# A change to a kernel

A Trainium2 kernel in raw Bass. Each change is traced through the code before it is run; then its result is given, and at the end why.

## The inputs

From the reference program:

~~~python
D_MODEL = 2048
BATCH = 1
SEQ = 512
DEPTH = 1
D_MIX = D_MODEL
N_MIXERS = 4
D_GROUP = D_MIX // N_MIXERS
HEAD_DIM = 128
N_HEADS = D_GROUP // HEAD_DIM
CHUNK = 128
CONV_WIDTH = 3
POOL_WINDOWS = (2, 4, 8, 16)
N_POOL = len(POOL_WINDOWS)
D_IN_PROJ = D_GROUP + 2 * D_GROUP + 3 * D_GROUP + D_GROUP
N_EXPERT_GROUPS = 4
EXPERTS_PER_GROUP = 8
N_EXPERTS = N_EXPERT_GROUPS * EXPERTS_PER_GROUP
TOP_K = 2
D_EXPERT = 768
MOE_BLOCK = 128
EPS = 1e-6
kernel_name = "hybrid_fourier_sgu_conv_pool_hmoe_encoder"
_drawn_inputs = setup_inputs
def setup_inputs(seed: int = 0) -> dict:
    key = jax.random.key(seed)
    ks = jax.random.split(key, 20)
    f32 = jnp.float32
    L = DEPTH
    def nrm(k, shape, scale):
        return jax.random.normal(k, shape, f32) * scale
    return {
        "x": nrm(ks[0], (BATCH, SEQ, D_MODEL), 1.0),
        "mix_norm": 1.0 + nrm(ks[1], (L, D_MODEL), 0.02),
        "w_in": nrm(ks[2], (L, D_MODEL, D_IN_PROJ), D_MODEL ** -0.5),
        "w_fourier": nrm(ks[3], (L, D_GROUP, D_GROUP), D_GROUP ** -0.5),
        "w_spatial": nrm(ks[4], (L, N_HEADS, CHUNK, CHUNK), CHUNK ** -0.5),
        "b_spatial": 1.0 + nrm(ks[5], (L, N_HEADS, CHUNK), 0.1),
        "conv_w": nrm(ks[6], (L, CONV_WIDTH, D_GROUP), CONV_WIDTH ** -0.5),
        "w_pool": nrm(ks[7], (L, N_POOL, HEAD_DIM, HEAD_DIM), HEAD_DIM ** -0.5),
        "pool_scale": 1.0 + nrm(ks[8], (L, D_GROUP), 0.1),
        "out_norm": 1.0 + nrm(ks[9], (L, N_MIXERS, D_GROUP), 0.02),
        "w_out": nrm(ks[10], (L, D_MIX, D_MODEL), D_MIX ** -0.5),
        "ffn_norm": 1.0 + nrm(ks[11], (L, D_MODEL), 0.02),
        "w_group": nrm(ks[12], (L, D_MODEL, N_EXPERT_GROUPS), D_MODEL ** -0.5),
        "b_group": nrm(ks[13], (L, N_EXPERT_GROUPS), 0.01),
        "w_router": nrm(ks[14], (L, D_MODEL, N_EXPERTS), D_MODEL ** -0.5),
        "b_router": nrm(ks[15], (L, N_EXPERTS), 0.01),
        "w_gate": nrm(ks[16], (L, N_EXPERTS, D_MODEL, D_EXPERT), D_MODEL ** -0.5),
        "w_up": nrm(ks[17], (L, N_EXPERTS, D_MODEL, D_EXPERT), D_MODEL ** -0.5),
        "w_down": nrm(ks[18], (L, N_EXPERTS, D_EXPERT, D_MODEL), D_EXPERT ** -0.5),
        "final_norm": 1.0 + nrm(ks[19], (D_MODEL,), 0.02),
    }
def setup_inputs(seed=0):
    import zlib
    import numpy as np
    out = dict(_drawn_inputs(seed))
    spreads = {}
    factors = {'ffn_norm': 2.684, 'b_group': 5.406, 'b_router': 6.74, 'final_norm': 2.912}
    for name, (base, spread) in spreads.items():
        noise = np.random.default_rng([zlib.crc32(name.encode()), seed]).standard_normal(out[name].shape)
        drawn = base * np.exp(spread * noise) if base else spread * noise
        out[name] = __import__('jax').numpy.asarray(drawn.astype(out[name].dtype))
    for name, factor in factors.items():
        out[name] = (out[name] * factor).astype(out[name].dtype)
    return out
~~~

## The kernel

This version passes the check below. Parts that the changes do not touch are left out, as marked.

~~~python
from contextlib import ExitStack
import concourse.bass as bass
import numpy as np
from concourse import mybir
F32 = mybir.dt.float32
I32 = mybir.dt.int32
U32 = mybir.dt.uint32
ALU = mybir.AluOpType
ACT = mybir.ActivationFunctionType
AX = mybir.AxisListType
P = 128
T = 512
D = 2048
DG = 512
HD = 128
NH = DG // HD
NT = T // P
KT = D // P
DIN = 7 * DG
NCH = DIN // DG
EPS = 1e-6
WINDOWS = (2, 4, 8, 16)
PAD = 8
POOLW = T + 2 * PAD
G = 4
EG = 8
E = G * EG
DE = 768
HF = DE // 2
FT = DE // P
SLOTS = 64
NSPLIT = T // SLOTS - 1
OVER = 2 * T // SLOTS
NA = 2 * NT
BIG = 1e30
QK = 4
NQ = KT // QK
GUS = 2 * NQ
DS = 4
C_MIX, C_OUT, C_SCALE, C_CONV, NCOL = 0, KT, 2 * KT, 2 * KT + NH, 2 * KT + NH + 3 * NH
def build(nc, x, mix_norm, w_in, w_fourier, w_spatial, b_spatial, conv_w, w_pool, pool_scale, out_norm,
          w_out, ffn_norm, w_group, b_group, w_router, b_router, w_gate, w_up, w_down, final_norm,
          dft_seq, dft_head, edge_scale, out):
    ctx = ExitStack()
    with ctx:
        def sem(name):
            return ctx.enter_context(nc.semaphore(name))
        KB = 256
        arena = ctx.enter_context(nc.sbuf_tensor("arena", [P, 53200], F32))
        ps = ctx.enter_context(nc.psum_tensor("banks", [P, 8, 512], F32))
        h2_dram = nc.dram_tensor("h2_rows", (T, D), F32).ap()
        def at(off, *dims):
            n = int(np.prod(dims))
            v = arena[:, off:off + n]
            if len(dims) == 2:
                v = v.rearrange("p (a b) -> p a b", a=dims[0])
            if len(dims) == 3:
                v = v.rearrange("p (a b c) -> p a b c", a=dims[0], b=dims[1])
            if len(dims) == 4:
                v = v.rearrange("p (a b c d) -> p a b c d", a=dims[0], b=dims[1], c=dims[2])
            return v
        X, H, W0, W1, Z, DFT, CD, SM = (k * KB for k in (0, 32, 64, 96, 128, 184, 200, 201))
        x_sb = at(X, NT, D)
        hT = at(H, KT, T)
        yT = at(H, KT, T)
        wbuf = [at(W0, KT, DG), at(W1, KT, DG)]
        zT = at(Z, NCH * NH, T)
        rows = at(Z + 27 * T, P)
# ... lines 69 to 71 left out
        wf = at(X, NH, DG)
        ab = at(X + 8 * KB, NT, NH, 2 * HD)
        vq = at(X + 24 * KB, NH, NT, HD)
        fT = at(Z, NH, T)
        rstd = at(Z + 16 * T, NH, T)
# ... lines 77 to 94 left out
        before = at(o, P); o += P
# ... lines 96 to 105 left out
        thr = at(o, NSPLIT); o += NSPLIT
        nums = at(o, OVER); o += OVER
        asg = at(o, NT, 2, 2); o += NA * 2
        slot = at(o, NT, 2); o += NA
        gidx = [at(o + k, 1).bitcast(U32) for k in (0, 1)]; o += 2
        held = at(o, 2); o += 2
        held_next = at(o, 2); o += 2
        over_f = at(o, OVER + 1); o += OVER + 1
        over_i = at(o, OVER + 1).bitcast(I32); o += OVER + 1
        assert o <= 53200, o
        ffn_row = at(188 * KB, D)
        h2 = [at(W0, D), at(W0 + 8 * KB, D)]
        h2T = at(W0 + 16 * KB, KT, P)
        gu = [at(Z + s * 12 * KB, QK, DE) for s in range(5)] + [at(H, QK, DE), at(H + 12 * KB, QK, DE),
                                                               at(W0, QK, DE)]
        hg = [at(H + 24 * KB, D), at(188 * KB, D)]
        junk2 = [at(196 * KB, 512), at(198 * KB, 512)]
        pick = at(196 * KB, NA, P)
        yb = at(W0 + 12 * KB, D)
        back = at(W0 + 20 * KB, T)
        tokens = at(W0 + 22 * KB, T)
        hTe = at(W0 + 24 * KB, KT, SLOTS)
        aT = at(W0 + 28 * KB, HF // P, P)
        act = at(W0 + 28 * KB + HF, HF)
        wd = [at(W1 + s * 8 * KB, D) for s in range(DS)]
        final_row = at(H, D)
        junk3 = [at(Z + t * 8 * KB, D) for t in range(NT)]
        o = W1 + 24 * KB
        lg = at(o, NT, G + E); o += NT * (G + E)
        prod = at(o, NT, G, EG); o += NT * E
        both = at(o, NT, 2, E); o += NT * 2 * E
        full = at(o, 2, NT, E); o += 2 * NT * E
        A = at(o, NT, E); o += NT * E
        tot = at(o, NT, E); o += NT * E
        Q = at(o, NT, E); o += NT * E
        t1 = at(o, NT, E); o += NT * E
        les = at(o, NT, EG); o += NT * EG
        les2 = at(o, NT, EG); o += NT * EG
        r8 = at(o, NT, EG); o += NT * EG
        oh = at(o, 2, NT, EG); o += 2 * NT * EG
        ohg = at(o, NT, G); o += NT * G
        lgm = at(o, NT, G); o += NT * G
        r4 = at(o, NT, G); o += NT * G
        v4 = at(o, 12, NT); o += 12 * NT
        extra = at(o, E); o += E
        over_end = at(o, E); o += E
        over_v = at(o, E); o += E
        assert o <= Z, (o, Z)
        split_cmp = at(W0 + 24 * KB, E, NSPLIT)
        id_cmp = at(W0 + 26 * KB, OVER, E)
        zero32 = at(W0 + 28 * KB, E)
        def yb_half(b, c):
            return yb[b * SLOTS:(b + 1) * SLOTS, c * (D // 2):(c + 1) * (D // 2)].rearrange("p (a b) -> p a b", a=2)
        win_v = w_in[0].rearrange("(k p) n -> p k n", p=P)
        wout_v = w_out[0].rearrange("(k p) n -> p k n", p=P)
        wg_v = w_gate[0].rearrange("e (p k) n -> e p k n", k=KT)
        wu_v = w_up[0].rearrange("e (p k) n -> e p k n", k=KT)
        wdn_v = w_down[0].rearrange("e (k p) n -> e p k n", p=P)
        x_v = x[0].rearrange("(t p) n -> p t n", p=P)
        out_v = out[0].rearrange("(t p) n -> p t n", p=P)
        x_landed = [sem(f"x_landed{t}") for t in range(NT)]
        rows_landed = sem("rows_landed")
        dft_landed = sem("dft_landed")
        router_landed = sem("router_landed")
        mixw_landed = sem("mixw_landed")
        w_landed = [sem("w_landed0"), sem("w_landed1")]
        x_back = sem("x_back")
        ffn_landed = sem("ffn_landed")
        final_landed = sem("final_landed")
        gu_landed = [sem(f"gu_landed{s}") for s in range(GUS)]
        wd_landed = [sem(f"wd_landed{s}") for s in range(DS)]
        consts = sem("consts")
        cols_ps, cols_ready = sem("cols_ps"), sem("cols_ready")
        x_sq, x_rms, x_rinv, xn_ready = sem("x_sq"), sem("x_rms"), sem("x_rinv"), sem("xn_ready")
        ht_ps, ht_stored = sem("ht_ps"), sem("ht_stored")
        z_ps, z_stored = sem("z_ps"), sem("z_stored")
        v_gelu, u_gelu = sem("v_gelu"), sem("u_gelu")
        ab_ps, ab_stored = sem("ab_ps"), sem("ab_stored")
        vq_ps, vq_stored = sem("vq_ps"), sem("vq_stored")
        ws_ps, ws_stored = sem("ws_ps"), sem("ws_stored")
        ft_ps, ft_stored = sem("ft_ps"), sem("ft_stored")
        mix_ps, mix_stored = sem("mix_ps"), sem("mix_stored")
        pooled, pool_ps, pool_stored = sem("pooled"), sem("pool_ps"), sem("pool_stored")
        conv_stored = sem("conv_stored")
        yf_ps, yf_stored = sem("yf_ps"), sem("yf_stored")
        sq_ready, ms_ps, rms_ready, y_normed = sem("sq_ready"), sem("ms_ps"), sem("rms_ready"), sem("y_normed")
        xo_ps, x2_stored = sem("xo_ps"), sem("x2_stored")
        x2_sq, x2_sum, x2_rms, x2_rinv = sem("x2_sq"), sem("x2_sum"), sem("x2_rms"), sem("x2_rinv")
        h2_ready = sem("h2_ready")
        h2_saved = [sem("h2_saved0"), sem("h2_saved1")]
        h2t_ps, h2t_act, h2t_dve = sem("h2t_ps"), sem("h2t_act"), sem("h2t_dve")
        logits_ps = sem("logits_ps")
        exp_in, exp_out, routed, counted = sem("exp_in"), sem("exp_out"), sem("routed"), sem("counted")
        pick_ready, plan_ps, plan_read, idx_ready = sem("pick_ready"), sem("plan_ps"), sem("plan_read"), sem("idx_ready")
        slots_shifted = sem("slots_shifted")
        rows_gathered = [sem("rows_gathered0"), sem("rows_gathered1")]
        hte_ps, hte_ready = sem("hte_ps"), sem("hte_ready")
        gu_used = [sem(f"gu_used{s}") for s in range(GUS)]
        silu_ready, act_ready = sem("silu_ready"), sem("act_ready")
        at_ps, at_ready = sem("at_ps"), sem("at_ready")
        wd_used = [sem(f"wd_used{s}") for s in range(DS)]
        tokens_ready, plan_kept = sem("tokens_ready"), sem("plan_kept")
        yb_act, yb_dve, back_ready = sem("yb_act"), sem("yb_dve"), sem("back_ready")
        comb_ps, comb_added = sem("comb_ps"), sem("comb_added")
        f_sq, f_rms, f_rinv, out_ready = sem("f_sq"), sem("f_rms"), sem("f_rinv"), sem("out_ready")
        out_saved = sem("out_saved")
        dve_done = sem("dve_done")
        turns = sem("turns")
        Z_FREE = 8
        OUT_TILES = NT * 4
        MIX_TILES = KT
        block = ctx.enter_context(nc.Block())
        @block.sync
        def _(sp):
            for t in range(NT):
                sp.dma_start(x_sb[:, t, :], x_v[:, t, :]).then_inc(x_landed[t], 16)
            for b in (0, 1):
                sp.dma_start(wbuf[b], win_v[:, :, b * DG:(b + 1) * DG]).then_inc(w_landed[b], 16)
            with sp.Fori(1, 3) as i:
                for b in (0, 1):
                    sp.wait_ge(z_ps, i * 8 + (4 * b - 4))
# ... lines 227 to 240 left out
            sp.dma_start(wbuf[1], wout_v[:, :, DG:2 * DG]).then_inc(w_landed[1], 16)
            sp.dma_start(ffn_row, ffn_norm.to_broadcast([P, D])).then_inc(ffn_landed, 16)
            def gate_up(e, s):
                src = (wg_v, wu_v)[s % 2]
                q = s // 2
                sp.dma_start(gu[s], src[e, :, q * QK:(q + 1) * QK, :]).then_inc(gu_landed[s], 16)
            for s in range(4):
                gate_up(0, s)
            sp.wait_ge(xo_ps, 4)
            sp.dma_start(wbuf[0], wout_v[:, :, 2 * DG:3 * DG]).then_inc(w_landed[0], 16)
            gate_up(0, 4)
            sp.wait_ge(xo_ps, 8)
            sp.dma_start(wbuf[1], wout_v[:, :, 3 * DG:4 * DG]).then_inc(w_landed[1], 16)
            for t in range(NT):
                sp.wait_ge(h2_ready, t + 1)
                sp.dma_start(h2_dram[t * P:(t + 1) * P, :], h2[t % 2]).then_inc(h2_saved[t % 2], 16)
            sp.wait_ge(xo_ps, OUT_TILES)
            gate_up(0, 5)
            gate_up(0, 6)
            def down(expert, k, s):
                sp.dma_start(wd[s], wdn_v[expert, :, k, :]).then_inc(wd_landed[s], 16)
            for k in range(DS - 1):
                down(0, k, k)
            sp.wait_ge(h2t_ps, 16)
            for b in (0, 1):
                sp.wait_ge(h2_saved[b], 32)
            gate_up(0, 7)
            sp.wait_ge(pick_ready, 1)
            down(0, DS - 1, DS - 1)
            def weights(e, expert, i, b, first=0):
                for s in range(GUS if not first else 0):
                    sp.wait_ge(gu_used[s], e)
                    gate_up(expert, s)
                for k in range(first, FT):
                    c = FT * b + k
                    if isinstance(i, int) and c < DS:
                        continue
                    sp.wait_ge(wd_used[c % DS], i * 3 + c // DS)
                    down(expert, k, c % DS)
            weights(0, 0, 0, 0, first=DS)
            weights(1, 1, 0, 1)
            with sp.Fori(1, E // 2) as i:
                for b in (0, 1):
                    weights(i * 2 + b, i * 2 + b, i, b)
            sp.wait_ge(counted, 1)
            n_over = sp.value_load(over_i[0:1, OVER:OVER + 1], min_val=0, max_val=OVER)
            with sp.If(n_over > 0):
                with sp.Fori(0, OVER // 2) as j:
                    for b in (0, 1):
                        expert = sp.value_load(over_i[0:1, bass.ds(j * 2 + b, 1)], min_val=0, max_val=E - 1)
                        weights(j * 2 + (E + b), expert, j + E // 2, b)
                sp.wait_ge(gu_used[5], E + OVER)
            sp.wait_ge(gu_used[5], E)
            sp.dma_start(final_row, final_norm.rearrange("(a n) -> a n", a=1).to_broadcast([P, D])).then_inc(final_landed, 16)
            for t in range(NT):
                sp.wait_ge(out_ready, t + 1)
                sp.dma_start(out_v[:, t, :], x_sb[:, t, :]).then_inc(out_saved, 16)
            sp.wait_ge(out_saved, 16 * NT)
        @block.gpsimd
        def _(pool):
            n = 0
            def made(ins):
                nonlocal n
                n += 1
                ins.then_inc(consts, 1)
                pool.wait_ge(consts, n)
# ... lines 307 to 320 left out
            made(g.iota(thr, [[SLOTS, NSPLIT]], SLOTS, 0, allow_small_or_imprecise_dtypes=True))
            made(g.iota(nums, [[1, OVER]], 0, 0, allow_small_or_imprecise_dtypes=True))
            made(g.iota(asg[:, :, :, 0], [[P, NT], [0, 2]], 0, 1, allow_small_or_imprecise_dtypes=True))
            pool.wait_ge(logits_ps, NT)
            g.iota(tokens, [[1, T]], 0, 0, allow_small_or_imprecise_dtypes=True).then_inc(tokens_ready, 1)
            def gather(e, b, first=False):
                pool.wait_ge(idx_ready, e + 1)
                if not first:
                    pool.wait_ge(hte_ps, e - 1)
                pool.sem_inc(turns, 1)
                g.indirect_dma_start(out=hg[b][0:SLOTS], out_offset=None, in_=h2_dram,
                                     in_offset=bass.IndirectOffsetOnAxis(ap=gidx[b][0:SLOTS], axis=0))\
                    .then_inc(rows_gathered[b], 16)
            for b in (0, 1):
                pool.wait_ge(h2_saved[b], 32)
            gather(0, 0, first=True)
            gather(1, 1, first=True)
            with pool.Fori(0, E // 2) as i:
                for b in (0, 1):
                    gather(i * 2 + (b + 2), b)
            n_over = pool.value_load(over_i[0:1, OVER:OVER + 1], min_val=0, max_val=OVER)
            with pool.If(n_over > 0):
                with pool.Fori(E // 2, (E + OVER) // 2) as i:
                    for b in (0, 1):
                        gather(i * 2 + (b + 2), b)
                for b in (0, 1):
                    pool.wait_ge(rows_gathered[b], 16 * ((E + OVER) // 2 + 1))
            for b in (0, 1):
                pool.wait_ge(rows_gathered[b], 16 * (E // 2 + 1))
        @block.scalar
        def _(ae):
# ... lines 352 to 368 left out
            ae.dma_start(wr[:, :, G:], w_router[0].rearrange("(p k) n -> p k n", k=KT)).then_inc(router_landed, 16)
            ae.dma_start(bias36[:, 0:G], b_group.to_broadcast([P, G])).then_inc(router_landed, 16)
            ae.dma_start(bias36[:, G:], b_router.to_broadcast([P, E])).then_inc(router_landed, 16)
            ae.sem_inc(z_stored, Z_FREE)
            def store_z(nth, dst, bank):
                ae.wait_ge(z_ps, nth)
                a.activation(dst, ps[:, bank, :], ACT.Copy).then_inc(z_stored, 1)
            with ae.Fori(0, 3) as i:
                for j in range(8):
                    store_z(i * 8 + (j + 1), zT[:, bass.ds(i * 8 + j, 1), :].rearrange("p a b -> p (a b)"), j)
# ... lines 379 to 391 left out
            def squares(group, done, count):
                ae.wait_ge(done, count)
                if group_order.index(group):
                    ae.wait_ge(ms_ps, group_order.index(group))
                for m in range(NH):
                    a.activation(sq[:, m, :], yT[:, group * NH + m, :], ACT.Square).then_inc(sq_ready, 1)
            group_order = [2, 3, 1, 0]
            def rms(nth):
                ae.wait_ge(ms_ps, nth + 1)
                a.activation(rstd[:, nth, :], ps[:, 4 + nth, :], ACT.Sqrt, bias=eps).then_inc(rms_ready, 1)
# ... lines 402 to 419 left out
            def store_h2t(t):
                for q in (0, 1):
                    ae.wait_ge(h2t_ps, 4 * t + q + 1)
                    if t:
                        ae.wait_ge(logits_ps, t)
                    a.activation(h2T[:, 4 * q:4 * q + 4, :].rearrange("p a b -> p (a b)"), ps[:, 4 + q, :], ACT.Copy)\
                        .then_inc(h2t_act, 1)
# ... lines 427 to 440 left out
            store_h2t(NT - 1)
            ae.wait_ge(exp_in, 1)
            a.activation(lgm, lgm, ACT.Exp).then_inc(exp_out, 1)
            ae.wait_ge(exp_in, 2)
            a.activation(v4[:, 5, :], v4[:, 5, :], ACT.Exp).then_inc(exp_out, 1)
            def store_rows_T(e):
                ae.wait_ge(hte_ps, e + 1)
                a.activation(hTe.rearrange("p (a b) c -> p a (b c)", a=2), ps[:, 2:4, :], ACT.Copy).then_inc(hte_ready, 1)
            def store_down(i, b):
                c = FT * b + FT - 1
                ae.wait_ge(wd_used[c % DS], i * 3 + (c // DS + 1))
                a.activation(yb_half(b, b), ps[b * SLOTS:(b + 1) * SLOTS, 6:8, :], ACT.Copy).then_inc(yb_act, 1)
            def blocks(i, first=False):
                for b in (0, 1):
                    e = i * 2 + b
                    if b:
                        if not first:
                            ae.wait_ge(comb_ps, i * 8)
                        store_down(i, 0)
                    ae.wait_ge(gu_used[GUS - 2], e + 1)
                    a.activation(act, ps[:, 0, 0:HF], ACT.Silu).then_inc(silu_ready, 1)
                    store_rows_T(e + 1)
                store_down(i, 1)
            store_rows_T(0)
            blocks(0, first=True)
            with ae.Fori(1, E // 2) as i:
                blocks(i)
            ae.wait_ge(counted, 1)
            n_over = ae.value_load(over_i[0:1, OVER:OVER + 1], min_val=0, max_val=OVER)
            with ae.If(n_over > 0):
                with ae.Fori(E // 2, (E + OVER) // 2) as i:
                    blocks(i)
                ae.wait_ge(comb_added, 4 * (E + OVER))
            ae.wait_ge(comb_added, 4 * E - 6)
            for t in range(NT):
                ae.wait_ge(comb_added, 4 * E - 6 + 2 * t)
                a.activation(junk3[t], x_sb[:, t, :], ACT.Square, accum_out=stat[:, t:t + 1]).then_inc(f_sq, 1)
                ae.wait_ge(f_sq, t + 1)
                a.activation(stat[:, NT + t:NT + t + 1], stat[:, t:t + 1], ACT.Sqrt, bias=eps, scale=1.0 / D)\
                    .then_inc(f_rms, 1)
        @block.tensor
        def _(pe):
            t_ = nc.tensor
            pe.wait_ge(consts, 2)
            pe.wait_ge(rows_landed, 64)
            t_.transpose(ps[:, 7, 0:NCOL], rows[0:NCOL], ident[0:NCOL, 0:NCOL]).then_inc(cols_ps, 1)
            for t in range(NT):
                pe.wait_ge(xn_ready, t + 1)
                for q in range(4):
                    if t >= 2:
                        pe.wait_ge(ht_stored, (t - 2) * 4 + q + 1)
                    elif t == 1 and q == 3:
                        pe.wait_ge(cols_ready, 1)
                    for k in range(4):
# ... lines 495 to 499 left out
            def project(w, b, nth):
                pe.wait_ge(w_landed[b], w)
                for m in range(4):
                    pe.wait_ge(z_stored, nth + m)
                    for k in range(KT):
                        mm = t_.matmul(ps[:, 4 * b + m, :], wbuf[b][:, k, m * P:(m + 1) * P], hT[:, k, :],
                                       start=(k == 0), stop=(k == KT - 1))
                    mm.then_inc(z_ps, 1)
            with pe.Fori(0, 3) as i:
                for b in (0, 1):
                    project(i * 16 + 16, b, i * 8 + (4 * b + 1))
            project(64, 0, 25)
            pe.wait_ge(dft_landed, 32)
            for s in range(NT):
                if s < 2:
                    pe.wait_ge(z_stored, Z_FREE + 24)
                else:
                    pe.wait_ge(ab_stored, s - 1)
                for h in range(NH):
# ... lines 519 to 534 left out
            for h in range(NH):
                if h == 3:
                    pe.wait_ge(ws_stored, 1)
                for c in (0, 1):
                    for s in range(NT):
                        mm = t_.matmul(ps[:, (h + 1) % 4, :], ab[:, s, h, c * HD:(c + 1) * HD], dft[:, c, s, :],
                                       start=(c == 0 and s == 0), stop=(c == 1 and s == NT - 1))
                mm.then_inc(ft_ps, 1)
            for h in range(NH):
                pe.wait_ge(vq_stored, h + 1)
                mm = t_.matmul(ps[:, 4 + h, :].rearrange("p (n q) -> p n q", n=NT), ones[0:1, :],
                               bsp[0:1, h:h + 1, :].to_broadcast([1, NT, P]), start=True, stop=False)
                for n in range(NT):
                    mm = t_.matmul(ps[:, 4 + h, n * P:(n + 1) * P], vq[:, h, n, :], wsT[:, h, :],
# ... lines 549 to 554 left out
            def mean_square(nth):
                pe.wait_ge(mix_stored, nth + 1)
                for m in range(NH):
                    pe.wait_ge(sq_ready, 4 * nth + m + 1)
                    mm = t_.matmul(ps[:, 4 + nth, :], mean_w, sq[:, m, :], start=(m == 0), stop=(m == NH - 1))
                mm.then_inc(ms_ps, 1)
            def fourier_out(m):
                pe.wait_ge(pool_stored, m + 1)
                for k in range(NH):
                    mm = t_.matmul(ps[:, m, :], wf[:, k, m * P:(m + 1) * P], fT[:, k, :],
                                   start=(k == 0), stop=(k == NH - 1))
                mm.then_inc(yf_ps, 1)
# ... lines 567 to 575 left out
            def out_tile(n, t):
                j = 4 * n + t
                if j >= 3:
                    pe.wait_ge(x2_stored, j - 2)
                for m, k in enumerate(order):
                    if j == 0:
                        pe.wait_ge(y_normed, m + 1)
                    mm = t_.matmul(ps[:, j % 3, :], yT[:, k, t * P:(t + 1) * P], wbuf[n % 2][:, k, :],
                                   start=(m == 0), stop=(m == KT - 1))
                mm.then_inc(xo_ps, 1)
            def transpose_h2(t):
                pe.wait_ge(h2_ready, t + 1)
                for q in range(4):
                    if t:
                        pe.wait_ge(h2t_act if q < 2 else h2t_dve, 2 * t - 1 + q % 2)
                    for k in range(4):
                        c = (4 * q + k) * P
                        mm = t_.transpose(ps[:, 4 + q, k * P:(k + 1) * P], h2[t % 2][:, c:c + P], ident)
                    mm.then_inc(h2t_ps, 1)
            def router(t):
                for k in range(KT):
                    if k == 0:
                        pe.wait_ge(h2t_act, 2 * t + 2)
                    if k == 8:
                        pe.wait_ge(h2t_dve, 2 * t + 2)
                    mm = t_.matmul(ps[:, 3, t * 64:t * 64 + G + E], h2T[:, k, :], wr[:, k, :],
                                   start=(k == 0), stop=(k == KT - 1))
                mm.then_inc(logits_ps, 1)
# ... lines 604 to 619 left out
            router(NT - 1)
            pe.wait_ge(routed, 1)
            t_.matmul(ps[:, 0, 0:NT * E], before, A.rearrange("p a b -> p (a b)"), start=True, stop=True)
            t_.matmul(ps[:, 1, 0:NT * E], ones, A.rearrange("p a b -> p (a b)"), start=True, stop=True)\
                .then_inc(counted, 1)
            def plan(e):
                pe.wait_ge(pick_ready, e + 1)
                for j in range(NA):
                    mm = t_.matmul(ps[:, 5, 0:2], pick[:, j, :], asg[:, j // 2, j % 2, :],
                                   start=(j == 0), stop=(j == NA - 1))
                mm.then_inc(plan_ps, 1)
            def transpose_rows(e, i, b):
                pe.wait_ge(rows_gathered[b], i * 16 + 16)
                pe.sem_inc(turns, 1)
                for k in range(KT):
                    c = (k % 8) * SLOTS
                    mm = t_.transpose(ps[:, 2 + k // 8, c:c + SLOTS], hg[b][0:SLOTS, k * P:(k + 1) * P],
                                      ident[0:SLOTS, 0:SLOTS])
                mm.then_inc(hte_ps, 1)
            def combine(pair, t):
                if t == 0:
                    pe.wait_ge(yb_act, pair * 2 + 2)
                    pe.wait_ge(yb_dve, pair * 2 + 2)
                    pe.wait_ge(back_ready, pair + 1)
                for c in (0, 1):
                    if t:
                        pe.wait_ge(comb_added, pair * 8 + (2 * t - 1 + c))
                    for n in (2 * c, 2 * c + 1):
                        mm = t_.matmul(ps[:, 2 + n, :], back[:, t * P:(t + 1) * P], yb[:, n * 512:(n + 1) * 512],
                                       start=True, stop=True)
                    mm.then_inc(comb_ps, 1)
            def block_products(e, i, b, last):
                pe.wait_ge(hte_ready, e + 1)
                for q in range(NQ):
                    pe.wait_ge(gu_landed[2 * q], e * 16 + 16)
                    pe.wait_ge(gu_landed[2 * q + 1], e * 16 + 16)
                    for kk in range(QK):
                        k = q * QK + kk
                        for u in (0, 1):
# ... lines 659 to 662 left out
                            if kk == QK - 1:
                                mm.then_inc(gu_used[2 * q + u], 1)
                    if last is not None and q in (1, 2):
                        combine(last, 2 * b + q - 1)
# ... lines 667 to 681 left out
                for k in range(FT):
                    c = FT * b + k
                    s = c % DS
                    pe.wait_ge(wd_landed[s], i * 48 + 16 * (c // DS + 1))
                    h, j = divmod(k, HF // P)
                    for n in (0, 1):
                        for c in (0, 1):
                            mm = t_.matmul(ps[c * SLOTS:(c + 1) * SLOTS, 6 + n, :], aT[:, j, h * SLOTS:(h + 1) * SLOTS],
                                           wd[s][:, (2 * c + n) * 512:(2 * c + n + 1) * 512],
                                           start=(k == 0), stop=(k == FT - 1))
                    mm.then_inc(wd_used[s], 1)
            plan(0)
            pe.wait_ge(idx_ready, 1)
# ... lines 695 to 704 left out
            with pe.If(n_over > 0):
                with pe.Fori(E // 2, (E + OVER) // 2) as i:
# ... lines 707 to 710 left out
                    for t in range(NT):
                        combine(i, t)
                pe.wait_ge(comb_added, 4 * (E + OVER))
            pe.wait_ge(comb_added, 4 * E)
        @block.vector
        def _(ve):
            v = nc.vector
            done = 0
            def then(ins):
                nonlocal done
                done += 1
                ins.then_inc(dve_done, 1)
                ve.wait_ge(dve_done, done)
# ... lines 724 to 726 left out
            def store_ht(t):
                for q in range(4):
                    ve.wait_ge(ht_ps, 4 * t + q + 1)
                    v.tensor_tensor(hT[:, 4 * q:4 * q + 4, t * P:(t + 1) * P],
                                    ps[:, (4 * t + q) % 8, :].rearrange("p (a b) -> p a b", a=4),
                                    cols[:, C_MIX + 4 * q:C_MIX + 4 * q + 4].rearrange("p (a b) -> p a b", b=1)
                                    .to_broadcast([P, 4, P]), ALU.mult).then_inc(ht_stored, 1)
            for t in range(NT):
                ve.wait_ge(x_rms, t + 1)
                v.reciprocal(stat[:, 8 + t:9 + t], stat[:, NT + t:NT + t + 1]).then_inc(x_rinv, 1)
                ve.wait_ge(x_rinv, t + 1)
                v.tensor_scalar(x_sb[:, t, :], x_sb[:, t, :], stat[:, 8 + t:9 + t], None, ALU.mult).then_inc(xn_ready, 1)
                if t:
                    store_ht(t - 1)
# ... lines 741 to 751 left out
            for m in range(NH):
                tap = [cols[:, C_CONV + NH * j + m:C_CONV + NH * j + m + 1] for j in range(3)]
                then(v.tensor_tensor(conv_a[:, 1:T + 1], zT[:, 16 + m, :], zT[:, 20 + m, :], ALU.mult))
                then(v.tensor_scalar(conv_t, conv_a[:, 0:T], tap[0], None, ALU.mult))
                for j in (1, 2):
                    then(v.scalar_tensor_tensor(conv_t, conv_a[:, j:T + j], tap[j], conv_t, ALU.mult, ALU.add))
                v.tensor_tensor(yT[:, 8 + m, :], conv_t, zT[:, 12 + m, :], ALU.mult).then_inc(conv_stored, 1)
            v.memset(pool_in[:, 0:PAD], 0.0)
            v.memset(pool_in[:, PAD + T:], 0.0)
            for g, w in enumerate(WINDOWS):
# ... lines 762 to 764 left out
                while width < w:
                    dst = pool_a if src is not pool_a else pool_b
                    n = POOLW - 2 * width + 1
                    then(v.tensor_tensor(dst[:, 0:n], src[:, 0:n], src[:, width:width + n], ALU.add))
                    src, width = dst, 2 * width
                o = PAD - w // 2
# ... lines 771 to 788 left out
            def store_h2t(t):
                for q in (2, 3):
                    ve.wait_ge(h2t_ps, 4 * t + q + 1)
                    if t:
                        ve.wait_ge(logits_ps, t)
                    v.tensor_copy(h2T[:, 4 * q:4 * q + 4, :].rearrange("p a b -> p (a b)"), ps[:, 4 + q, :])\
                        .then_inc(h2t_dve, 1)
            ve.wait_ge(x_back, 16)
            ve.wait_ge(ffn_landed, 16)
            for n in range(4):
                for t in range(NT):
                    j = 4 * n + t
                    ve.wait_ge(xo_ps, j + 1)
                    tile = x_sb[:, t, n * 512:(n + 1) * 512]
                    v.tensor_tensor(tile, ps[:, j % 3, :], tile, ALU.add).then_inc(x2_stored, 1)
                    if n == 3:
                        if t:
                            store_h2t(t - 1)
                        ve.wait_ge(x2_sq, 13 + t)
                        v.tensor_reduce(stat[:, 12 + t:13 + t], part[:, t, :], AX.X, ALU.add).then_inc(x2_sum, 1)
                        ve.wait_ge(x2_rms, t + 1)
                        v.reciprocal(stat[:, 20 + t:21 + t], stat[:, 16 + t:17 + t]).then_inc(x2_rinv, 1)
# ... lines 811 to 819 left out
            def col(n):
                return v4[:, n, :].rearrange("p (a b) -> p a b", b=1)
            def over_last(ap, *shape):
                return ap.to_broadcast([P, *shape])
            ve.wait_ge(logits_ps, NT)
            ve.wait_ge(router_landed, 64)
            ve.wait_ge(consts, 13)
            then(v.tensor_tensor(lg, ps[:, 3, 0:256].rearrange("p (a b) -> p a b", a=NT)[:, :, 0:G + E],
                                 bias36.rearrange("p (a b) -> p a b", a=1).to_broadcast([P, NT, G + E]), ALU.add))
            lgg = lg[:, :, 0:G]
            then(v.tensor_reduce(v4[:, 0, :], lgg, AX.X, ALU.max))
            v.tensor_tensor(lgm, lgg, over_last(col(0), NT, G), ALU.subtract).then_inc(exp_in, 1)
            then(v.tensor_tensor(ohg, lgg, over_last(col(0), NT, G), ALU.is_ge))
            then(v.tensor_tensor(r4, ohg, pri4.rearrange("p (a b) -> p a b", a=1).to_broadcast([P, NT, G]), ALU.mult))
            then(v.tensor_reduce(v4[:, 1, :], r4, AX.X, ALU.max))
            then(v.tensor_tensor(ohg, r4, over_last(col(1), NT, G), ALU.is_equal))
            ohg_b = ohg.rearrange("p a (b c) -> p a b c", c=1).to_broadcast([P, NT, G, EG])
            then(v.tensor_tensor(prod, lg[:, :, G:].rearrange("p a (b c) -> p a b c", b=G), ohg_b, ALU.mult))
            then(v.tensor_reduce(les, prod.rearrange("p a b c -> p a c b"), AX.X, ALU.add))
            pri8_b = pri8.rearrange("p (a b) -> p a b", a=1).to_broadcast([P, NT, EG])
            cur = les
            for k in (0, 1):
                m = 2 + 2 * k
                then(v.tensor_reduce(v4[:, m, :], cur, AX.X, ALU.max))
                then(v.tensor_tensor(r8, cur, over_last(col(m), NT, EG), ALU.is_ge))
                then(v.tensor_tensor(r8, r8, pri8_b, ALU.mult))
                then(v.tensor_reduce(v4[:, m + 1 if k == 0 else 6, :], r8, AX.X, ALU.max))
                then(v.tensor_tensor(oh[:, k], r8, over_last(col(m + 1 if k == 0 else 6), NT, EG), ALU.is_equal))
                if k == 0:
                    then(v.scalar_tensor_tensor(les2, oh[:, 0], -BIG, les, ALU.mult, ALU.add))
                    cur = les2
            v.tensor_tensor(v4[:, 5, :], v4[:, 4, :], v4[:, 2, :], ALU.subtract).then_inc(exp_in, 1)
            for k in (0, 1):
                then(v.tensor_tensor(full[:, k].rearrange("p a (b c) -> p a b c", b=G),
                                     oh[:, k].rearrange("p a (b c) -> p a b c", b=1).to_broadcast([P, NT, G, EG]),
                                     ohg_b, ALU.mult))
            v.tensor_tensor(A, full[:, 0], full[:, 1], ALU.add).then_inc(routed, 1)
            ve.wait_ge(exp_out, 2)
            then(v.tensor_reduce(v4[:, 7, :], lgm, AX.X, ALU.add))
            then(v.tensor_scalar(v4[:, 8, :], v4[:, 5, :], 1.0, None, ALU.add))
            then(v.tensor_tensor(v4[:, 9, :], v4[:, 7, :], v4[:, 8, :], ALU.mult))
            then(v.reciprocal(asg[:, :, 0, 1], v4[:, 9, :]))
            then(v.tensor_tensor(asg[:, :, 1, 1], asg[:, :, 0, 1], v4[:, 5, :], ALU.mult))
            ve.wait_ge(counted, 1)
            then(v.tensor_copy(tot.rearrange("p a b -> p (a b)"), ps[:, 1, 0:NT * E]))
            for t in range(1, NT):
                then(v.tensor_tensor(tot[:, t, :], tot[:, t - 1, :], tot[:, t, :], ALU.add))
            then(v.tensor_copy(Q.rearrange("p a b -> p (a b)"), ps[:, 0, 0:NT * E]))
            then(v.tensor_tensor(Q[:, 1:NT, :], Q[:, 1:NT, :], tot[:, 0:NT - 1, :], ALU.add))
            then(v.tensor_tensor(split_cmp, tot[:, NT - 1, :].rearrange("p (a b) -> p a b", b=1)
                                 .to_broadcast([P, E, NSPLIT]),
                                 thr.rearrange("p (a b) -> p a b", a=1).to_broadcast([P, E, NSPLIT]), ALU.is_gt))
            then(v.tensor_reduce(extra, split_cmp, AX.X, ALU.add))
            then(v.memset(zero32, 0.0))
            then(v.tensor_tensor_scan(over_end, zero32, extra, 0.0, ALU.add, ALU.add))
            then(v.tensor_tensor(id_cmp, over_end.rearrange("p (a b) -> p a b", a=1).to_broadcast([P, OVER, E]),
                                 nums.rearrange("p (a b) -> p a b", b=1).to_broadcast([P, OVER, E]), ALU.is_le))
            then(v.tensor_reduce(over_f[:, 0:OVER], id_cmp, AX.X, ALU.add))
            then(v.tensor_scalar(over_f[:, 0:OVER], over_f[:, 0:OVER], float(E - 1), None, ALU.min))
            then(v.tensor_copy(over_f[:, OVER:], over_end[:, E - 1:E]))
            v.tensor_copy(over_i, over_f).then_inc(counted, 1)
            then(v.tensor_tensor(over_v, over_end, extra, ALU.subtract))
            then(v.tensor_scalar(over_v, over_v, float(SLOTS), float(SLOTS * (E - 1)), ALU.mult, ALU.add))
            then(v.tensor_tensor(over_v, over_v, e64, ALU.subtract))
            then(v.tensor_scalar(t1, Q, float(SLOTS), None, ALU.is_ge))
            then(v.tensor_tensor(t1, t1, over_v.rearrange("p (a b) -> p a b", a=1).to_broadcast([P, NT, E]), ALU.mult))
            then(v.tensor_tensor(Q, Q, t1, ALU.add))
            then(v.tensor_tensor(Q, Q, e64.rearrange("p (a b) -> p a b", a=1).to_broadcast([P, NT, E]), ALU.add))
            for k in (0, 1):
                then(v.tensor_tensor(full[:, k], full[:, k], Q, ALU.mult))
                then(v.tensor_reduce(slot[:, :, k], full[:, k], AX.X, ALU.add))
            def compare():
                v.tensor_tensor(pick, iota64.rearrange("p (a b) -> p a b", a=1).to_broadcast([P, NA, P]),
                                slot.rearrange("p a (b c) -> p (a b) c", c=1).to_broadcast([P, NA, P]),
                                ALU.is_equal).then_inc(pick_ready, 1)
            def next_compare(e):
                v.tensor_scalar(slot, slot, -float(SLOTS), None, ALU.add).then_inc(slots_shifted, 1)
                ve.wait_ge(slots_shifted, e)
                compare()
            def read_plan(e, b):
                ve.wait_ge(plan_ps, e + 1)
                r = slice(b * SLOTS, (b + 1) * SLOTS)
                v.tensor_copy(held_next[r], ps[r, 5, 0:2])
                v.tensor_copy(gidx[b], ps[:, 5, 0:1]).then_inc(idx_ready, 1)
            def keep_plan(pair):
                ve.wait_ge(idx_ready, pair * 2 + 2)
                v.tensor_copy(held, held_next).then_inc(plan_kept, 1)
            def add_rows(pair, t):
                for c in (0, 1):
                    ve.wait_ge(comb_ps, pair * 8 + (2 * t + c + 1))
                    tile = x_sb[:, t, c * 1024:(c + 1) * 1024].rearrange("p (a b) -> p a b", a=2)
                    v.tensor_tensor(tile, ps[:, 2 + 2 * c:4 + 2 * c, :], tile, ALU.add).then_inc(comb_added, 1)
            def store_down(i, b):
                c = FT * b + FT - 1
                ve.wait_ge(wd_used[c % DS], i * 3 + (c // DS + 1))
                h = 1 - b
                v.tensor_copy(yb_half(b, h), ps[h * SLOTS:(h + 1) * SLOTS, 6:8, :]).then_inc(yb_dve, 1)
            def block_steps(e, i, b, last):
                if last is not None:
                    add_rows(last, 2 * b)
                    add_rows(last, 2 * b + 1)
                if b:
                    ve.wait_ge(plan_kept, i + 1)
                    v.tensor_scalar(back, tokens, held[:, 0:1], held[:, 1:2], ALU.is_equal, ALU.mult)\
                        .then_inc(back_ready, 1)
                    store_down(i, 0)
                ve.wait_ge(gu_used[GUS - 1], e + 1)
                ve.wait_ge(silu_ready, e + 1)
                v.tensor_tensor(act, ps[:, 1, 0:HF], act, ALU.mult).then_inc(act_ready, 1)
                if not b:
                    ve.wait_ge(plan_kept, i + 1)
                read_plan(e + 2, b)
                ve.wait_ge(at_ps, e + 1)
                v.tensor_copy(aT.rearrange("p a b -> p (a b)"), ps[:, 4, 0:HF]).then_inc(at_ready, 1)
                next_compare(e + 3)
                if b:
                    ve.wait_ge(back_ready, i + 1)
                    keep_plan(i + 1)
                    store_down(i, 1)
            compare()
            read_plan(0, 0)
            next_compare(1)
            read_plan(1, 1)
            next_compare(2)
            ve.wait_ge(tokens_ready, 1)
            keep_plan(0)
            block_steps(0, 0, 0, None)
            block_steps(1, 0, 1, None)
            with ve.Fori(1, E // 2) as i:
                for b in (0, 1):
                    block_steps(i * 2 + b, i, b, i - 1)
            for t in range(NT):
                add_rows(E // 2 - 1, t)
            n_over = ve.value_load(over_i[0:1, OVER:OVER + 1], min_val=0, max_val=OVER)
            with ve.If(n_over > 0):
                with ve.Fori(E // 2, (E + OVER) // 2) as i:
                    for b in (0, 1):
                        block_steps(i * 2 + b, i, b, None)
                    for t in range(NT):
                        add_rows(i, t)
                ve.wait_ge(comb_added, 4 * (E + OVER))
            ve.wait_ge(comb_added, 4 * E)
            ve.wait_ge(final_landed, 16)
            for t in range(NT):
                ve.wait_ge(f_rms, t + 1)
                v.reciprocal(stat[:, 8 + t:9 + t], stat[:, NT + t:NT + t + 1]).then_inc(f_rinv, 1)
# ... lines 966 to 968 left out
_INS = ["x", "mix_norm", "w_in", "w_fourier", "w_spatial", "b_spatial", "conv_w", "w_pool", "pool_scale", "out_norm",
        "w_out", "ffn_norm", "w_group", "b_group", "w_router", "b_router", "w_gate", "w_up", "w_down", "final_norm"]
def tables():
# ... lines 972 to 981 left out
    return {
        "dft_seq": np.stack([np.cos(seq), np.sin(seq)]).astype(np.float32),
        "dft_head": np.concatenate([np.cos(head) * scale, -np.sin(head) * scale], axis=1).astype(np.float32),
        "edge_scale": np.tile(edge.reshape(1, -1), (P, 1)).astype(np.float32),
    }
def kernel(**inputs):
    import concourse.bacc as bacc
    from concourse.bass_utils import run_bass_kernel_spmd
    nc = bacc.Bacc("TRN2", target_bir_lowering=False, num_devices=1)
    arrays, args = {}, []
    given = {name: np.ascontiguousarray(inputs[name]) for name in _INS}
    for name, a in {**given, **tables()}.items():
        arrays[f"in_{name}"] = a
        args.append(nc.dram_tensor(f"in_{name}", a.shape, mybir.dt.from_np(a.dtype), kind="ExternalInput").ap())
    args.append(nc.dram_tensor("out_0", (1, T, D), F32, kind="ExternalOutput").ap())
# ... lines 997 to 1000 left out
~~~

## The check

Each version is built for the chip and then run in the instruction-level simulator with its race detector on. The run must end, and the outputs must be finite and agree with the reference within bounds. A version can fail by a data race, a semaphore race, a deadlock, NaN or inf, wrong values, a read of memory that it has not written, or a refusal by the build. The simulator fills memory that was never written with NaN and refuses most reads of bytes that still belong to an earlier tile. The race detector takes semaphore waits and drains, with what follows from them, as order. Queue order serves between TensorE's matmuls and transposes, except in the row-tile case below; on another engine it does not order a compute instruction's write after an earlier compute instruction's read, whatever the distance. It also counts as data races, when nothing orders them, two engines on one PSUM bank and 32-partition quadrant, reads included; two matmuls from different row tiles of one tiling mode into one bank and quadrant; and two Pool instructions in which different Q7 cores both read or both write the same 16 partitions, the cores being counted from each operand's start partition. A wait on an engine's compute instruction covers its earlier compute instructions. Most reads of SBUF or PSUM bytes last written under another tensor's name are refused, padding included.

## Change 1, to the kernel above

~~~diff
--- before.py
+++ after.py
@@ -195,7 +195,8 @@
         h2_saved = [sem("h2_saved0"), sem("h2_saved1")]
         h2t_ps, h2t_act, h2t_dve = sem("h2t_ps"), sem("h2t_act"), sem("h2t_dve")
         logits_ps = sem("logits_ps")
-        exp_in, exp_out, routed, counted = sem("exp_in"), sem("exp_out"), sem("routed"), sem("counted")
+        exp_in, exp_out, routed = sem("exp_in"), sem("exp_out"), sem("routed")
+        counted, over_ready = sem("counted"), sem("over_ready")
         pick_ready, plan_ps, plan_read, idx_ready = sem("pick_ready"), sem("plan_ps"), sem("plan_read"), sem("idx_ready")
         slots_shifted = sem("slots_shifted")
         rows_gathered = [sem("rows_gathered0"), sem("rows_gathered1")]
@@ -265,24 +266,32 @@
             for b in (0, 1):
                 sp.wait_ge(h2_saved[b], 32)
             gate_up(0, 7)
-            sp.wait_ge(pick_ready, 1)
+            sp.wait_ge(over_ready, 1)
             down(0, DS - 1, DS - 1)
-            def weights(e, expert, i, b, first=0):
-                for s in range(GUS if not first else 0):
-                    sp.wait_ge(gu_used[s], e)
-                    gate_up(expert, s)
-                for k in range(first, FT):
-                    c = FT * b + k
-                    if isinstance(i, int) and c < DS:
-                        continue
-                    sp.wait_ge(wd_used[c % DS], i * 3 + c // DS)
-                    down(expert, k, c % DS)
-            weights(0, 0, 0, 0, first=DS)
-            weights(1, 1, 0, 1)
+            def next_gate_up(e, expert, s):
+                sp.wait_ge(gu_used[s], e)
+                gate_up(expert, s)
+            def next_down(expert, i, b, k):
+                c = FT * b + k
+                sp.wait_ge(wd_used[c % DS], i * 3 + c // DS)
+                down(expert, k, c % DS)
+            def weights(e, expert, i, b):
+                for s in range(GUS):
+                    next_gate_up(e, expert, s)
+                for k in range(FT):
+                    next_down(expert, i, b, k)
+            for s in range(5):
+                next_gate_up(1, 1, s)
+            for k in range(DS, FT):
+                next_down(0, 0, 0, k)
+            for s in range(5, GUS):
+                next_gate_up(1, 1, s)
+            for k in range(FT):
+                next_down(1, 0, 1, k)
             with sp.Fori(1, E // 2) as i:
                 for b in (0, 1):
                     weights(i * 2 + b, i * 2 + b, i, b)
-            sp.wait_ge(counted, 1)
+            sp.wait_ge(over_ready, 1)
             n_over = sp.value_load(over_i[0:1, OVER:OVER + 1], min_val=0, max_val=OVER)
             with sp.If(n_over > 0):
                 with sp.Fori(0, OVER // 2) as j:
@@ -465,7 +474,7 @@
             blocks(0, first=True)
             with ae.Fori(1, E // 2) as i:
                 blocks(i)
-            ae.wait_ge(counted, 1)
+            ae.wait_ge(over_ready, 1)
             n_over = ae.value_load(over_i[0:1, OVER:OVER + 1], min_val=0, max_val=OVER)
             with ae.If(n_over > 0):
                 with ae.Fori(E // 2, (E + OVER) // 2) as i:
@@ -872,12 +881,6 @@
             then(v.tensor_reduce(extra, split_cmp, AX.X, ALU.add))
             then(v.memset(zero32, 0.0))
             then(v.tensor_tensor_scan(over_end, zero32, extra, 0.0, ALU.add, ALU.add))
-            then(v.tensor_tensor(id_cmp, over_end.rearrange("p (a b) -> p a b", a=1).to_broadcast([P, OVER, E]),
-                                 nums.rearrange("p (a b) -> p a b", b=1).to_broadcast([P, OVER, E]), ALU.is_le))
-            then(v.tensor_reduce(over_f[:, 0:OVER], id_cmp, AX.X, ALU.add))
-            then(v.tensor_scalar(over_f[:, 0:OVER], over_f[:, 0:OVER], float(E - 1), None, ALU.min))
-            then(v.tensor_copy(over_f[:, OVER:], over_end[:, E - 1:E]))
-            v.tensor_copy(over_i, over_f).then_inc(counted, 1)
             then(v.tensor_tensor(over_v, over_end, extra, ALU.subtract))
             then(v.tensor_scalar(over_v, over_v, float(SLOTS), float(SLOTS * (E - 1)), ALU.mult, ALU.add))
             then(v.tensor_tensor(over_v, over_v, e64, ALU.subtract))
@@ -941,6 +944,12 @@
             next_compare(1)
             read_plan(1, 1)
             next_compare(2)
+            then(v.tensor_tensor(id_cmp, over_end.rearrange("p (a b) -> p a b", a=1).to_broadcast([P, OVER, E]),
+                                 nums.rearrange("p (a b) -> p a b", b=1).to_broadcast([P, OVER, E]), ALU.is_le))
+            then(v.tensor_reduce(over_f[:, 0:OVER], id_cmp, AX.X, ALU.add))
+            then(v.tensor_scalar(over_f[:, 0:OVER], over_f[:, 0:OVER], float(E - 1), None, ALU.min))
+            then(v.tensor_copy(over_f[:, OVER:], over_end[:, E - 1:E]))
+            v.tensor_copy(over_i, over_f).then_inc(over_ready, 1)
             ve.wait_ge(tokens_ready, 1)
             keep_plan(0)
             block_steps(0, 0, 0, None)
~~~

### Trace

1. The diff in order.
   - Semaphores: `counted` stays and `over_ready` is new.
   - Sync queue: the wait before `down(0, DS - 1, DS - 1)` changes from `pick_ready` 1 to `over_ready` 1.
   - Sync queue: `weights` is split into `next_gate_up` and `next_down`. The first two experts' loads are reissued as gate/up slots 0..4 of expert 1, down 4..5 of expert 0, gate/up slots 5..7 of expert 1, and down 0..5 of expert 1.
   - Sync and ScalarE: the waits before `value_load` of `over_i` move from `counted` to `over_ready`.
   - VectorE: five instructions (`id_cmp`, three on `over_f`, and the copy to `over_i`) move from before the `over_v` work to after `next_compare(2)`. The last one now increments `over_ready`.

2. Does the reissued load order close a cycle?
   - `next_gate_up(1, 1, s)` for s = 0..4 waits `gu_used[s]` ≥ 1, which block 0's products supply. Those products need only expert 0's gate/up loads, all eight of which are issued earlier.
   - `next_down(0, 0, 0, 4)` has c = 4 and waits `wd_used[0]` ≥ 1. k = 5 waits `wd_used[1]` ≥ 1. Both follow from block 0's k = 0 and 1, loaded by `down(0, k, k)`.
   - Slots 5..7 wait `gu_used` ≥ 1, again from block 0. Expert 1's downs have c = 6..11. The first, c = 6, waits `wd_used[2]` ≥ 1, and the last, c = 11, waits `wd_used[3]` ≥ 2.
   - c = 10 and 11 need the second use of slots 2 and 3, which are c = 6 and 7, both already issued. The thresholds equal the old ones, so this closes without a cycle.
   - In the loop, i = 1, b = 0, c = 0 waits `wd_used[0]` ≥ 3, that is c = 0, 4, 8 done. At i = 15, b = 1, c = 11 the wait is 45 + 2 = 47. Both match three uses per slot per pair.

3. Does the wait on `over_ready` stall anything VectorE needs first?
   - Before its increment VectorE runs `compare`, `read_plan(0,0)`, `next_compare(1)`, `read_plan(1,1)` and `next_compare(2)`. These need `plan_ps` 1 and 2, made by PE from `pick` and `asg`, with no `wd` data.
   - Sync has already issued gate/up 7 and downs 0..2 by then. The printed lines show no cycle. The startup lines of PE are partly left out (695-704).

4. Is `wd[3]` safe from the moved reads?
   - `wd[3]` starts at W1 + 24 KB, where the routing temporaries start, `over_end` among them.
   - `id_cmp` and the copy into `over_f[:, OVER:]` still read `over_end` late. The load of `wd[3]` now waits `over_ready`, incremented by the final copy, and `then` makes each earlier read complete first. That wait covers this buffer.

5. Are the readers of `over_i` ordered after its write?
   - Sync and ScalarE wait `over_ready` explicitly.
   - The Pool `value_load` follows gathers waiting on `idx_ready` up to 34. The increments from the third on come from VectorE instructions after the copy to `over_i`, and a wait on an engine's compute instruction covers its earlier compute instructions.
   - PE's own `value_load` lines are left out.
   - `counted` is now raised only by PE's matmul in the printed lines, and VectorE's `ve.wait_ge(counted, 1)` is met by that.

6. Which memory do the moved instructions write?
   - `over_f` and `over_i` lie in the small area, apart from the reused regions.
   - `id_cmp = at(W0 + 26 * KB, OVER, E)` has 16 × 32 = 512 words. KB is 256 words, so it covers W0 + 26 KB to W0 + 28 KB on all 128 partitions.
   - `hTe = at(W0 + 24 * KB, KT, SLOTS)` has 16 × 64 = 1024 words, or 4 KB: W0 + 24 KB to W0 + 28 KB. Its second half is exactly `id_cmp`.
   - `split_cmp` (32 × 7 = 224 words at W0 + 24 KB) and `zero32` (at W0 + 28 KB, under `aT`) stay in their earlier place.

7. Can `hTe` be written while `id_cmp` is live? The chain to the first write of `hTe` is as follows.
   - `read_plan(0, 0)` ends with `v.tensor_copy(gidx[b], ps[:, 5, 0:1]).then_inc(idx_ready, 1)`, so `idx_ready` reaches 1.
   - Pool `gather(0, 0, first=True)` waits only `idx_ready` ≥ 1, then raises `rows_gathered[0]` to 16.
   - PE `transpose_rows` waits `rows_gathered[b]` at 16 for block 0 and raises `hte_ps` to 1.
   - ScalarE `store_rows_T(0)` waits `hte_ps` ≥ 1 and writes all of `hTe` by `a.activation(hTe.rearrange(...), ps[:, 2:4, :], ACT.Copy)`.
   - Every printed event in that chain hangs on `read_plan(0, 0)`, which comes before the moved `id_cmp` instruction on VectorE.

8. Does some wait bring ScalarE behind the moved read and write?
   - The new signal `over_ready` is awaited only by Sync, and by ScalarE after all 32 blocks. The `dve_done` waits belong to VectorE.
   - Could the left-out PE lines order it? They may hold `plan(1)` and even `plan(2)`, whose `pick_ready` 2 and 3 are raised by `next_compare(1)` and `next_compare(2)`, both still ahead of `id_cmp`. The diff adds no PE wait.
   - `idx_ready` 3 comes only in block 0 after `act`, which itself needs `hTe`, so it cannot be a gate either.
   - In the reverse direction, VectorE waits on nothing of ScalarE between `read_plan(0, 0)` and `id_cmp`: `plan_ps` 2 and `slots_shifted` say nothing of `hte_ready`.

9. What did the old place give? There `id_cmp` was written and reduced under `then` before the first `compare()`, so `pick_ready` 1, `plan_ps` 1, `idx_ready` 1, the gather and the transposes all followed it. The move takes that chain away.
   - Now `tensor_tensor` into `id_cmp` and `tensor_reduce` out of it stand beside ScalarE's write and PE's matmul reads of the same bytes.
   - The Trainium skill's big-picture page says that engines run in parallel, ordered only through semaphores, and that unsynchronised access to the same memory is a hazard. Even if the gather's couple of microseconds hides the overlap in time, the detector asks for waits.

10. Weighing: the load order, `wd[3]` and the `over_i` readers close on printed waits. The write of `id_cmp` over the upper half of `hTe` against `store_rows_T(0)` has no ordering on any schedule. Damaged `hTe` values or a damaged overflow list would only come with an unlucky timing. The forecast is a data race in SBUF between VectorE and ScalarE.

Verdict before the run: it fails with a data race (chance of passing: 4 in 100).

### Result

The version failed with a data race.

~~~text
RaceCondition: Single-core race (core 0)
WRITE(arena) without proper synchronization with prior op WRITE(arena) which is DVE instruction #199, but this WRITE is only synchronized with DVE instructions through #194.
Prior Instruction I-3450 : DVE TensorTensor out=[dt.float32@arena_set+23040:[[53200, 128], [1, 512]]] in=[dt.float32@arena_set+32304:[[53200, 128], [0, 16], [1, 32]], dt.float32@arena_set+52848:[[53200, 128], [1, 16], [0, 32]]] op=AluOpType.is_le  update:S[dve_done]++1
Current Instruction I-925 : ACT Activation wait:S[hte_ps]>=1 out=[dt.float32@arena_set+22528:[[53200, 128], [1, 1024]]] in=[dt.float32@banks_set+1024:[[4096, 128], [1, 1024]], 0, 1, 0] func=ActivationFunctionType.Copy  update:S[hte_ready]++1
~~~

## Trying a fix

Step 7 found this fault: DVE #199 is the moved `id_cmp` write, 512 words at 23040; I-925 is `store_rows_T(0)` writing `hTe`, 1024 words from 22528. ACT is ordered only through #194. The late temporary needs bytes with no other engine's use then: `back`.

~~~diff
--- before.py
+++ after.py
@@ -153,5 +153,5 @@
         assert o <= Z, (o, Z)
         split_cmp = at(W0 + 24 * KB, E, NSPLIT)
-        id_cmp = at(W0 + 26 * KB, OVER, E)
+        id_cmp = at(W0 + 20 * KB, OVER, E)
         zero32 = at(W0 + 28 * KB, E)
         def yb_half(b, c):
~~~

`id_cmp` then fills exactly the 512 words of `back`, which VectorE first writes in block 1, after the reduction completes under `then`. Earlier `h2T` uses there end with `logits_ps` at `NT`, which VectorE has awaited. `tokens` starts right behind. No wait is added, so no new cycle. The remaining risk is a left-out PE line that likely would still expect the second `counted` increment; that is small. Chance of passing: 88 in 100.

The patched version passed the check.

The run confirms that with `id_cmp` in the bytes of `back` the reported race is gone and no second fault shows; the patched version was not run on a chip. The patch cures the fault. It adds no wait and gives up nothing: the five instructions stay at their late place. The forecast's fear of a second `counted` increment was a guess at left-out PE lines, and the run did not bear it out.

## Why change 1 failed

The rule that decides is the check's own: a wait on an engine's compute instruction covers that instruction and its earlier compute instructions, never later ones. Before the change the `id_cmp` work finished under `then` ahead of the first `compare()`, so every signal that led to the gather and the transposes carried it along.

A chip runs the engines in parallel, and the Trainium skill's big-picture page calls unsynchronised access a real hazard. The gather's latency may hide it (not run).

The trace in hindsight. The cause was reached: steps 6 and 7 decided it. Step 8's allowance for left-out plans fits the message. Recounted and right: 512 and 1024 words, 224 for `split_cmp`, thresholds 3 and 47, `idx_ready` 34, `pick_ready` 3. Steps 3, 5 and 8 rested partly on left-out PE lines. For step 8, the message settles that those bring no order with the moved write; for step 3, the patched version's run ended, so the wait on `over_ready` closed no cycle there. That run also passed with the load order of step 2, the wait for `wd[3]` of step 4 and the `over_i` readers of step 5 in place, though it tested none of them alone.

To carry over. When instructions are moved later past a signal that another engine's work follows, list the bytes they read and write and check which other buffers share those bytes. Wherever another engine uses the same bytes and one of the two uses is a write, some wait must still order the two, in either direction; otherwise the moved instructions need other bytes.
